# A change to a kernel

A Trainium2 kernel in raw Bass. Each change is traced through the code before it is run; then its result is given, and at the end why.

## The inputs

From the reference program:

~~~python
D_MODEL = 2048
BATCH = 1
SEQ = 512
DEPTH = 1
DEC_BATCH = 8
DEC_SEQ = 4
PAST_LEN = 2048
PAGE_SIZE = 128
D_MIX = D_MODEL
N_GROUPS = 4
D_GROUP = D_MIX // N_GROUPS
HEAD_DIM = 64
N_HEADS_FOX = D_GROUP // HEAD_DIM
N_HEADS_SB = D_GROUP // HEAD_DIM
POOL_WINDOWS = (2, 4, 8, 16)
POOL_MAX = max(POOL_WINDOWS)
POOL_CH = D_GROUP // len(POOL_WINDOWS)
CONV_W = 4
LRU_BLOCKS = 8
LRU_BLOCK_DIM = D_GROUP // LRU_BLOCKS
LRU_C = 8.0
D_FF = 4 * D_MODEL
D_IN = 9 * D_GROUP + N_HEADS_FOX
QBLOCK = 128
FORGET_BIAS = 2.0
EPS = 1e-6
kernel_name = 'hybrid_pool_rglru_fox_stickbreak_step'
~~~

The reference program's inputs, by name, type and shape:

~~~text
x_prompt: float32 [1, 512, 2048]
x_sample: float32 [8, 4, 2048]
cache_fox_kv: float32 [1, 160, 128, 2, 8, 64]
cache_fox_logf: float32 [1, 160, 128, 8]
cache_sb_kv: float32 [1, 160, 128, 2, 8, 64]
state_pool: float32 [1, 8, 15, 512]
state_conv: float32 [1, 8, 3, 512]
state_lru: float32 [1, 8, 512]
page_table: int32 [8, 16]
norm1_g: float32 [1, 2048]
w_in: float32 [1, 2048, 4616]
pool_w: float32 [1, 4, 128, 128]
pool_scale: float32 [1, 512]
conv_w: float32 [1, 4, 512]
conv_b: float32 [1, 512]
lru_wa: float32 [1, 8, 64, 64]
lru_ba: float32 [1, 512]
lru_wx: float32 [1, 8, 64, 64]
lru_bx: float32 [1, 512]
lru_lambda: float32 [1, 512]
fox_bf: float32 [1, 8]
fox_q_g: float32 [1, 64]
fox_k_g: float32 [1, 64]
out_g: float32 [1, 2048]
w_out: float32 [1, 2048, 2048]
norm2_g: float32 [1, 2048]
w_up: float32 [1, 2048, 8192]
w_down: float32 [1, 8192, 2048]
~~~

## The kernel

This version passes the check below. Parts that the changes do not touch are left out, as marked.

~~~python
from contextlib import ExitStack
import numpy as np
import concourse.bass as bass
from concourse import mybir
F32 = mybir.dt.float32
F32R = mybir.dt.float32r
I32 = mybir.dt.int32
ALU = mybir.AluOpType
ACT = mybir.ActivationFunctionType
AX_X = mybir.AxisListType.X
P = 128
D_MODEL, D_GROUP, D_FF = 2048, 512, 8192
SEQ, DEC_BATCH, DEC_SEQ = 512, 8, 4
NEW = DEC_BATCH * DEC_SEQ
TOK = SEQ + NEW
HALF = TOK // 2
# ... lines 17 to 19 left out
PAGE, PAST = 128, 2048
PAGES = PAST // PAGE
POOL_PAGES = 160
HEADS, HEAD_DIM = 8, 64
# ... lines 24 to 37 left out
UP_UNITS, DOWN_UNITS, ROW_PAIRS = 32, 48, 8
UNITS_MLP = UP_UNITS + DOWN_UNITS
HID_SLOTS, RING, RAW = 7, 4, 6
def window(s):
    return 2 * s // 3, 2 * (s + ROW_PAIRS) // 3
HID_LOADS = window(DOWN_UNITS - 1)[1]
FIRST_TILES = window(0)[1]
def user_of(i):
    return max(s for s in range(DOWN_UNITS) if window(s)[0] <= i)
A11, A12, A21, A22 = range(4)
P1, P2, P6, P5, P7, P4, P3 = range(7)
RUN = []
for _v in range(UNITS_MLP):
    RUN += [(_v, P1), (_v - 1, P3)] if _v not in (0, UP_UNITS) else [(_v - 1, P3)] * (_v > 0) + [(_v, P1)]
    RUN += [(_v, _o) for _o in (P2, P6, P5, P7, P4)]
RUN.append((UNITS_MLP - 1, P3))
X_HIGH_AT, X_LOW_AT = {0: P7, 1: P4, 2: P3}, {1: P7, 2: P4, 3: P3}
AT = {_x: _n for _n, _x in enumerate(RUN)}
def depth(v):
    if v < UP_UNITS:
        return D_MODEL // 256
    k0, k1 = window(v - UP_UNITS)
    return k1 - k0
# ... lines 61 to 67 left out
_W = [("norm1", 16), ("norm2", 16), ("out_g", 16), ("pool_scale", 4), ("conv_w", 16), ("conv_b", 4),
      ("ba", 4), ("bx", 4), ("lam", 4), ("fox_q", 1), ("fox_k", 1), ("fox_b", 1), ("head_row", 1)]
PARAM, _at = {}, 0
for _name, _n in _W:
    PARAM[_name] = _at
    _at += _n
N_PARAM = _at
_K = [("ident", P), ("ones", P), ("same_head", P), ("diagonal", P + 1),
      ("two_rows", HEADS), ("pool_rec", GT * POOL_MAX), ("before", P), ("sum_rows", HEADS), ("minus_one", 1)]
CONST, _at = {}, 0
for _name, _n in _K:
    CONST[_name] = _at
    _at += _n
N_CONST = _at
_D = [("fox_new", DEC_BATCH * NEW), ("sb_new", DEC_BATCH * NEW), ("own_head", D_GROUP), ("spread", P),
      ("after", P), ("same_row", P), ("query", DEC_SEQ)]
DCONST, _at = {}, 0
for _name, _n in _D:
    DCONST[_name] = _at
    _at += _n
N_DCONST = _at
# ... lines 89 to 95 stand in the diff
    A_RAW = A_CONST + 8192 + 4096 + 2176
    A_PROJ = A_RAW + 6 * CHUNK * 4
    SLOT = GT * TOK * 4
    A_ACT = A_PROJ + IN_GROUPS * SLOT
    A_END = 229344
    def at(name, shape, dt, offset):
        return nc.alloc_sbuf_tensor_at(name, shape, dt, offset=offset)
    class Region:
        def __init__(self, start, end):
            self.next, self.end = start, end
        def take(self, name, shape, dt=F32):
            size = int(np.prod(shape[1:])) * 4
            t = at(name, shape, dt, self.next)
            self.next += (size + 31) // 32 * 32
            assert self.next <= self.end, (name, self.next, self.end)
            return t
    r = Region(A_CONST, A_CONST + 8192)
    const = r.take("const", [P, N_CONST])
    par = r.take("par", [P, N_PARAM])
    logit = r.take("logit", [HEADS, TOK])
    derived = r.take("derived", [P, 24])
# ... lines 117 to 205 left out
    r = Region(A_PROJ + 8 * SLOT, A_ACT)
    n2_tmp = [r.take(f"n2_tmp{i}", [P, TOK]) for i in range(4)]
    r = Region(A_CONST + 8192, A_RAW)
    sum_tmp = [r.take(f"sum_tmp{i}", [P, TOK]) for i in range(2)]
    HALF_K = KT // 2
    A_N2 = A_PROJ + 8 * SLOT
    A_RES = A_PROJ + 4 * SLOT
    A_LINES = A_N2 + 8192
    A_XOP0 = A_LINES + 3 * HALF * 4
    XOP = 2 * HALF_K * HALF * 4
    A_UP_RAW = A_XOP0 + 2 * XOP
    A_UP_SUM = A_UP_RAW + RAW * 4096
    A_RING = BASE + XOP
    A_XOP6 = A_RING + 3 * 8192
    A_XOP = [A_XOP0, A_XOP0 + XOP, A_PROJ, A_PROJ + XOP, BASE, A_RES, A_XOP6]
    A_HID = A_RES + XOP
    assert A_UP_SUM + 2 * 4096 <= A_END
    x_op = [at(f"x_op{o}", [P, 2, HALF_K, HALF], F32R, A_XOP[o]) for o in range(7)]
    x_dif = {o: at(f"x_dif{o}", [P, HALF_K, HALF], F32, A_XOP[o] + XOP // 2) for o in (P6, P5, P7, P4)}
    up_raw = [at(f"up_raw{i}", [P, 1024], F32, A_UP_RAW + 4096 * i) for i in range(RAW)]
    up_sum = [at(f"up_sum{i}", [P, 1024], F32, A_UP_SUM + 4096 * i) for i in range(2)]
# ... lines 227 to 238 stand in the diff
    down_raw = [at(f"down_raw{i}", [P, 768], F32, DOWN_AT[x]) for i, x in enumerate((5, 0, 3, 4, 6, 7, 1, 2))]
    down_sum = [at(f"down_sum{i}", [P, 768], F32, A_UP_RAW + 3072 * (RAW + i)) for i in range(2)]
    down_ring = [at(f"down_ring{i}", [P, 2, 768], F32R, (A_RING + 6144 * i) if i < RING - 1 else A_N2) for i in range(RING)]
    A_ROWS = A_UP_RAW + 3072 * (RAW + 2)
    A_PAIR = [A_XOP0 + 2 * HID, A_PROJ + 2 * HID, A_ROWS, A_ROWS + 16 * HALF]
    A_PAIR += [A_RES + HID + 16 * HALF * j for j in range(4)]
    assert A_PAIR[3] + 16 * HALF <= A_END and A_PAIR[7] + 16 * HALF <= A_HID + 14 * HALF * 4
    rows = [at(f"rows{j}", [P, 4, HALF], F32, A_PAIR[j]) for j in range(ROW_PAIRS)]
    bank = ctx.enter_context(nc.psum_tensor("bank", [P, 8, 512], F32))
    spare = bank[:, 6:8, 0:HALF]
    def halves(x):
        return x.rearrange("p (h t) -> p h t", h=2)
    def high_of(row):
        return halves(row[:, 0:2 * SPAN])[:, :, 0:HALF]
    def low_a(row):
        return halves(row[:, 0:2 * SPAN])[:, :, HALF:SPAN]
    def low_b(row):
        return halves(row[:, 2 * SPAN:])
    gate_rows = proj[:, U_POOL, GT - 1]
    def turn_bank(n):
        return 4 + (n + 2) % 4
# ... lines 260 to 372 left out
    d_max = sem("d_max")
# ... lines 374 to 381 left out
    d_total = sem("d_total")
# ... lines 383 to 388 left out
    d_y = sem("d_y")
    x_joined = sem("x_joined")
    res_stored = [sem(f"res_stored{i}") for i in range(2)]
    hid_stored = sem("hid_stored")
    rows_loaded = [sem(f"rows_loaded{i}") for i in range(2)]
    first_in = [sem(f"first_in{o}") for o in range(7)]
    class After:
        def __init__(self, s, left):
            self.s, self.left = s, left
        def at(self, n):
            return self.s, self.left + n
    xr_in = [After(s, n) for s, n in zip(wo_loaded + v_first, (16 * KT // 2, 16 * KT // 2, 64, 64))]
    part_in = [After(s, n) for s, n in ((small_in, 5 * 16), (table_in, 16), (signs_in, 16), (early_outs, 4 * 16))]
    raw_in = [After(s, n) for s, n in zip(x_loaded + k_loaded[:2] + w_piece_in[:2], 4 * [16] + 2 * [1024] + 2 * [16])]
    hid_loaded = [After(s, n) for s, n in zip(v_loaded + k_loaded[2:] + [lf_gather], (1024, 1024, 960, 960, 1024, 1024, 144))]
    x_normed, x_mixed, product_done = After(d_shift, 16), After(d_weight, 16), After(d_pt, 16)
    x_op_high, x_op_low = After(f_score, 32), After(s_score, 32)
    s1_made, s2_made, s3_made, s4_made = (After(s, 32) for s in (f_max, f_exp, f_prob, s_prob))
    op_high, op_low = After(f_pt, 32), After(s_pt, 32)
    line_copied, combined = After(f_av, 32), After(s_av, 32)
# ... lines 409 to 415 stand in the diff
        def __init__(self, eng, s):
            self.eng, self.s, self.n = eng, s, 0
        def then(self, ins):
            ins.then_inc(self.s, 1)
            self.n += 1
            return self.n
        def wait(self, n=None):
            self.eng.wait_ge(self.s, self.n if n is None else n)
    ENGINES = 5
    def end_stage(eng, n):
        eng.sem_inc(stage_end, 1)
        eng.wait_ge(stage_end, ENGINES * n)
    def load_chunk(sp, c0, i=0, step=0):
        if not (c0 < 2 and step == 0):
            sp.wait_ge(w_low, c0 - 1 + step * i)
        sp.dma_start(w_raw[c0 % 2][:], weights[bass.ds(c0 - 1 + step * i, 1)].rearrange("a p n -> (a p) n")
                     ).then_inc(w_loaded[c0 % 2], 16)
    def high_part(act, c0, i=0, step=0):
        act.wait_ge(w_loaded[c0 % 2], 16 * (c0 // 2 + 1) + 8 * step * i)
        if c0 == 2 and step == 0:
# ... lines 436 to 438 left out
        nc.scalar.activation(w_hi[c0 % 2][:], w_raw[c0 % 2][:], ACT.Copy).then_inc(w_high, 1)
# ... lines 440 to 447 left out
    def low_part(dve, c0, i=0, step=0):
        dve.wait_ge(w_high, c0 + 1 + step * i)
        nc.vector.tensor_tensor(w_lo[c0 % 2][:], w_raw[c0 % 2][:], w_hi[c0 % 2][:].bitcast(F32),
                                ALU.subtract).then_inc(w_low, 1)
    def products(base, hi, lo, row, begin, end):
        spans = [(0, 0, SPAN), (1, SPAN, SPAN), (2, 2 * SPAN, 2 * THIRD)]
        def high():
            for b, t, n in spans:
                ins = nc.tensor.matmul(bank[:, base + b, 0:n], hi, row[:, t:t + n], start=begin, stop=end)
            return ins
        def low():
            for b, t, _ in spans[:2]:
                ins = nc.tensor.matmul(bank[:, base + b, 0:HALF], lo, row[:, t:t + HALF], start=False, stop=False)
            return ins
        if begin:
            high()
            return low()
        low()
# ... lines 466 to 519 left out
    def copy_extra(act, out, n, done, rows=P):
        act.wait_ge(strips, done)
        b = tile_of(n)
        nc.scalar.activation(out[:, :, 0:EXTRA], bank[0:rows, b:b + 2, HALF:SPAN], ACT.Copy)
        nc.scalar.activation(out[:, :, EXTRA:], halves(bank[0:rows, b + 2, 0:2 * THIRD]), ACT.Copy).then_inc(extra, 1)
# ... lines 525 to 528 left out
    def low_parts(row, src, s):
        x, hi = halves(src), high_of(row).bitcast(F32)
        nc.vector.tensor_tensor(low_a(row), x[:, :, 0:EXTRA], hi[:, :, 0:EXTRA], ALU.subtract)
        nc.vector.tensor_tensor(low_b(row), x[:, :, EXTRA:], hi[:, :, EXTRA:], ALU.subtract).then_inc(s, 1)
    def gained_low(row, src, gain, s):
        x, hi = halves(src), high_of(row).bitcast(F32)
        nc.vector.scalar_tensor_tensor(out=low_a(row), in0=x[:, :, 0:EXTRA], scalar=gain, in1=hi[:, :, 0:EXTRA],
                                       op0=ALU.mult, op1=ALU.subtract)
        nc.vector.scalar_tensor_tensor(out=low_b(row), in0=x[:, :, EXTRA:], scalar=gain, in1=hi[:, :, EXTRA:],
                                       op0=ALU.mult, op1=ALU.subtract).then_inc(s, 1)
    def square_tile(act, src, t, tmp, k0, t0):
        if t >= t0 + 2:
            act.wait_ge(summed, k0 + t - 1)
        elif t0 > 0:
            act.wait_ge(y_low, k0 + t - 1)
        nc.scalar.activation(tmp[t % 2][:], src, ACT.Square).then_inc(squares, 1)
# ... lines 545 to 554 left out
    def group_norm_act(act, own):
        act.wait_ge(d_comb, 2 * DEC_BATCH)
        root(act, own, group_root(0)[:], J_Y, GT)
        for t in range(2 * GT):
# ... lines 559 to 562 left out
            nc.scalar.activation(high_of(y_row(t)), halves(n2_tmp[t % 2][:]), ACT.Copy).then_inc(y_high, 1)
    def sum_square(dve, t, tmp, total, k0, t0):
        dve.wait_ge(squares, k0 + t + 1)
        if t == t0:
            nc.vector.tensor_copy(total[:], tmp[t % 2][:]).then_inc(summed, 1)
        else:
            dve.wait_ge(summed, k0 + t)
            nc.vector.tensor_tensor(total[:], total[:], tmp[t % 2][:], ALU.add).then_inc(summed, 1)
    def group_norm_dve(dve, early_copy):
        def low(t):
            dve.wait_ge(y_high, t + 1)
            low_parts(y_row(t), n2_tmp[t % 2][:], y_low)
        for t in range(2 * GT):
# ... lines 576 to 580 left out
            if t >= 1:
                low(t - 1)
            if t == 2:
                early_copy(LATE[1])
        low(2 * GT - 1)
# ... lines 586 to 623 left out
        before = len(range(i, 4 * UP_UNITS, RAW)) if i < RAW else 0
        return i, 16 * (before + (v - UP_UNITS) // 2 + 1)
    def raw(v, block_):
        i, _ = piece_slot(v, block_)
        return (up_raw if v < UP_UNITS else down_raw)[i][:, 0:P * depth(v)]
    def sums(v, i):
        return (up_sum if v < UP_UNITS else down_sum)[i][:, 0:P * depth(v)]
    def factor(v, o):
        return {P1: raw(v, A11), P2: raw(v, A12), P6: sums(v, 1), P5: sums(v, 0), P7: raw(v, A21), P4: raw(v, A22),
                P3: sums(v, 1)}[o]
    def part_of(n, i):
        u = RUN[n][0]
        return (ring if u < UP_UNITS else down_ring)[n % RING][:, i, 0:P * depth(u)]
    def freed(m):
        v, b = divmod(m, 4)
        return {A11: s3_made.at(v + 1) if v else op_low.at(1), A12: s4_made.at(v + 1), A21: op_low.at(AT.get((v, P7), 0) + 1),
                A22: op_low.at(AT.get((v, P4), 0) + 1)}[b]
    block = ctx.enter_context(nc.Block())
    @block.sync
    def _(sp):
# ... lines 644 to 669 left out
        for c in range(2, C_OUT):
# ... lines 671 to 691 left out
            if c == 24:
                sp.wait_ge(new_lf, 1)
                sp.wait_ge(lf_rows, 1)
                for b in range(DEC_BATCH):
                    r0 = ROWS * (b % 4) + ROWS - HEADS
                    k0 = 4 * PAGE + DEC_SEQ * b
                    sp.dma_start(decay[r0:r0 + HEADS, b // 4, k0:k0 + DEC_SEQ],
# ... lines 699 to 779 left out
        before = {0: (LAST_UP + 1, LAST_UP + 2), 1: (LAST_UP + 4,), 2: (LAST_UP,), 3: (LAST_UP + 1,),
                  6: (LAST_UP + 4, LAST_UP + 5), 7: (LAST_UP + 5, LAST_UP)}
        for v in range(UNITS_MLP):
            for b in (A11, A12, A21, A22) if v < UP_UNITS else (A21, A22, A11, A12) if v < UP_UNITS + 2 else (A11, A21, A12, A22):
# ... lines 784 to 787 left out
                elif v >= UP_UNITS and i in before:
                    for x in before[i]:
                        sp.wait_ge(*freed(x))
                elif v >= UP_UNITS:
                    sp.wait_ge(*product_done.at(AT[UP_UNITS - 1, P4] + 1))
                elif m >= RAW:
                    sp.wait_ge(*freed(m - RAW))
                if v < UP_UNITS:
                    src = w_up[v, b]
                else:
                    k0, k1 = window(v - UP_UNITS)
                    src = w_down[(v - UP_UNITS) % ROW_PAIRS, b][:, P * k0:P * k1]
# ... lines 800 to 807 left out
    def _(pool):
# ... lines 809 to 825 left out
        for g in range(GT):
# ... lines 827 to 856 left out
            nc.gpsimd.tensor_tensor(d[:], d[:], u, ALU.subtract).then_inc(pool_diff, 1)
# ... lines 858 to 866 left out
        def load_values(u):
# ... lines 868 to 877 left out
            for c in range(4) if u else (0, 1):
# ... lines 879 to 881 left out
                elif c == 0:
                    pool.wait_ge(strips, 4 * (C_OUT - 1) + 1)
                for j in range(4):
                    pool.dma_start(v_ring[:, n % V_SLOTS, j],
                                   (fox_v, sb_v)[x][bass.ds(pages[4 * j + c], 1)].rearrange("a p n -> (a p) n")
                                   ).then_inc(v_loaded[c], 16)
        pool.wait_ge(table_in, 16)
        load_values(0)
        pool.wait_ge(strips, 4 * C_OUT)
        nc.gpsimd.memset(c_prompt[:].bitcast(F32), 0.0).then_inc(q_cleared, 1)
        for x in range(2):
            own.then(nc.gpsimd.memset(q_pad[x][:], 0.0))
        own.wait()
        pool.sem_inc(q_cleared, 1)
        pool.wait_ge(v_turned, 5)
        nc.gpsimd.memset(pt_new[:], 0.0).then_inc(q_cleared, 1)
        for u in range(1, 2 * DEC_BATCH):
            load_values(u)
        end_stage(pool, 1)
        for j in range(ROW_PAIRS):
# ... lines 902 to 915 stand in the diff
            else:
                pool.wait_ge(*product_done.at(AT[UP_UNITS + user_of(i - HID_SLOTS), P3] + 1))
            q = i % UP_UNITS
            pool.wait_ge(hid_stored, 16 * (q + 1))
# ... lines 920 to 927 stand in the diff
            if j >= 2:
                pool.wait_ge(rows_loaded[j % 2], 16 * (j // 2))
# ... lines 930 to 950 stand in the diff
    def _(act):
        own = Own(act, act_own)
        def f(out, in_, func, **kw):
            return nc.scalar.activation(out, in_, func, **kw)
        act.wait_ge(par_in, 16)
        act.sem_inc(w_high, 1)
        for q in range(4):
            act.wait_ge(piece_loaded(q), 16)
            f(w_hi[1][:, piece(q)], w_raw[1][:, piece(q)], ACT.Copy).then_inc(piece_high(q)[0], 1)
            act.wait_ge(x_loaded[q], 16)
            for t in range(4 * q, 4 * q + 4):
                f(high_of(x_act[:, t]), halves(x_in[:, t]), ACT.Copy, scale=pcol("norm1", t)).then_inc(a_high, 1)
        def gate_copy():
            act.wait_ge(gate_mm, 1)
            f(halves(gate_rows), spare, ACT.Copy).then_inc(gate_parts, 1)
        def input_squares(q0):
            for q in range(q0, q0 + 2):
                f(x_sq[:, 4 * q:4 * q + 4], x_in[:, 4 * q:4 * q + 4], ACT.Square).then_inc(x_squares, 1)
        def softplus_lam():
            e1 = derived[:, 16:20]
# ... lines 971 to 1000 left out
        def input_scale(g):
# ... lines 1002 to 1004 left out
            f(lr[:], proj[:, G_LRU, g], ACT.Square).then_inc(gelu_in, 1)
# ... lines 1006 to 1008 left out
        def pool_out(g):
            act.wait_ge(src_out, 32)
            act.wait_ge(spare_mm, SPARE["pool", g] + 1)
            f(halves(proj[:, Y_POOL, g]), spare, ACT.Copy, scale=pcol("pool_scale", g)).then_inc(spare_read, 1)
        def head_square(t):
# ... lines 1014 to 1018 left out
            f(sq_tmp[:], proj[:, (FK, FQ)[t // 4], t % 4], ACT.Square).then_inc(head_sq, 1)
# ... lines 1020 to 1031 left out
        for c in range(1, C_OUT):
# ... lines 1033 to 1037 left out
            elif 3 <= c < C_OUT - 1:
# ... lines 1039 to 1045 left out
            if c == 5:
                act.wait_ge(consts_in, 16)
                f(ident_r[:], ident, ACT.Copy)
                f(diagonal_r[:], cc("diagonal", 0, P + 1), ACT.Copy)
                f(two_rows_r[:], cc("two_rows", 0, HEADS), ACT.Copy)
# ... lines 1051 to 1080 left out
        def v_store(n):
            act.wait_ge(v_turned, n + 1)
            x, tt = divmod(n, 5)
            if tt < 4:
                f(v_tok[x][:, tt], bank[:, turn_bank(n)], ACT.Copy).then_inc(v_stored, 1)
            else:
                act.wait_ge(c_ready, x + 1)
                f(v_new[x][0:NEW], bank[0:NEW, turn_bank(n)], ACT.Copy).then_inc(v_stored, 1)
# ... lines 1089 to 1092 left out
        f(c_prompt[0:HEADS], pc[0:HEADS], ACT.Copy).then_inc(v_stored, 1)
# ... lines 1094 to 1111 left out
        def prompt_turned(k):
# ... lines 1113 to 1116 left out
            f(pts[:, 0:n], bank[:, 2, 0:n], ACT.Copy).then_inc(s_ptsb, 1)
# ... lines 1118 to 1123 left out
        def prompt_out(k):
# ... lines 1125 to 1127 left out
            f(proj[o:o + HEAD_DIM, Y_SB, h // 2, P * q:P * q + P], bank[o:o + HEAD_DIM, 3, P:2 * P], ACT.Copy
              ).then_inc(s_y, 1)
        def seq_exp(u):
            act.wait_ge(d_max, u // 2 + 1)
# ... lines 1132 to 1147 left out
        def seq_turned(u):
# ... lines 1149 to 1153 left out
            own.then(f(pt_t[:], bank[:, 5].rearrange("p (j r) -> p j r", j=4), ACT.Copy))
            f(pt_new[0:NEW], bank[0:NEW, 6, 2 * P:3 * P], ACT.Copy).then_inc(d_ptsb, 1)
# ... lines 1156 to 1161 left out
        def early_square(n):
# ... lines 1163 to 1170 left out
            to = y_tmp[:] if r else y_total[:, g]
            f(to[:, 0:TOK - DEC_SEQ], proj[:, y_slot[g], r, 0:TOK - DEC_SEQ], ACT.Square).then_inc(y_part_sq, 1)
        def new_square(g):
            act.wait_ge(d_y, 2 * DEC_BATCH - 1 + g)
            f(y_new[:, g].rearrange("p t r -> p r t"), proj[:, y_slot[g], 0:GT - 1, TOK - DEC_SEQ:], ACT.Square
              ).then_inc(y_part_sq, 1)
        def last_square(g):
            act.wait_ge((f_y, s_y)[g], UNITS)
            f(n2_tmp[g][:], proj[:, y_slot[g], GT - 1], ACT.Square).then_inc(y_part_sq, 1)
# ... lines 1180 to 1221 left out
        def op_high_part(n):
# ... lines 1223 to 1225 left out
            if o in (P1, P2, P4):
                i, count = piece_slot(v, {P1: A11, P2: A12, P4: A22}[o])
                act.wait_ge(*raw_in[i].at(count))
            else:
                act.wait_ge(*{P6: s2_made, P5: s1_made, P7: s3_made, P3: s4_made}[o].at(v + 1))
            f(part_of(n, 0), factor(v, o), ACT.Copy).then_inc(op_high.s, 1)
# ... lines 1232 to 1246 left out
        def op_source(o):
            if o in x_dif:
                return x_dif[o][:]
            k0, h = {P1: (0, 0), P2: (HALF_K, 0), P3: (HALF_K, 1)}[o]
            return x_res[:, k0:k0 + HALF_K, HALF * h:HALF * h + HALF]
        X_READY = {P1: x_normed.at(8), P2: x_normed.at(KT), P6: x_mixed.at(2), P5: x_mixed.at(1), P7: x_mixed.at(3),
                   P4: x_mixed.at(4), P3: x_normed.at(KT)}
        def x_high(o):
            act.wait_ge(*X_READY[o])
            f(x_op[o][:, 0], op_source(o), ACT.Copy).then_inc(x_op_high.s, 1)
        x_high(P1)
        x_high(P2)
        op_high_part(RING - 1)
        x_high(P6)
        x_high(P5)
        def copy_line(v, n, line):
            act.wait_ge(*product_done.at(n + 1))
            if v:
                act.wait_ge(*combined.at(2 * v - (1 if line == ROOT_LINE else 0)))
            f(lines[:, line], bank[:, 4 * (v % 2) + X_BANK, 0:HALF], ACT.Copy).then_inc(line_copied.s, 1)
        def first_relu(v):
            act.wait_ge(*combined.at(2 * v + 1))
# ... lines 1269 to 1286 stand in the diff
            if o == P6:
                copy_line(v, n, MID_LINE)
            if o == P7:
                copy_line(v, n, TOP_LINE)
            if n + RING < len(RUN):
                op_high_part(n + RING)
            if n in X_HIGH_AT:
                x_high(X_HIGH_AT[n])
            if o == P4 and v < UP_UNITS:
                first_relu(v)
# ... lines 1297 to 1304 stand in the diff
        v = nc.vector
        dve.sem_inc(evac, 3)
        dve.sem_inc(extra, 1)
        dve.wait_ge(par_in, 16)
        dve.wait_ge(w_loaded[0], 16)
        v.tensor_tensor(w_gate[:], w_raw[0][:, 0:KT * ROWS].rearrange("p (k n) -> p k n", k=KT),
                        par[:, PARAM["norm1"]:PARAM["norm1"] + KT].rearrange("p (k n) -> p k n", n=1)
                        .to_broadcast([P, KT, ROWS]), ALU.mult).then_inc(w_low, 1)
        for q in range(4):
            dve.wait_ge(*piece_high(q))
            v.tensor_tensor(w_lo[1][:, piece(q)], w_raw[1][:, piece(q)], w_hi[1][:, piece(q)].bitcast(F32), ALU.subtract
                            ).then_inc(piece_low(q)[0], 1)
            for t in range(4 * q, 4 * q + 4):
                dve.wait_ge(a_high, t + 1)
                gained_low(x_act[:, t], x_in[:, t], pcol("norm1", t), a_low)
        def input_sums(first, end):
            for q in range(first, end):
                dve.wait_ge(x_squares, q + 1)
                if q >= 2:
                    dve.wait_ge(x_folds, q - 1)
# ... lines 1325 to 1344 left out
        def forget_sum():
            low = sq_tmp[0:HEADS]
            dve.wait_ge(scaled, 1)
            own.then(v.tensor_scalar(low, logit[:], par[0:HEADS, PARAM["fox_b"]:PARAM["fox_b"] + 1], 0.0,
# ... lines 1349 to 1351 left out
            v.tensor_tensor(logit[:], low, rs_tmp[0:HEADS], ALU.subtract).then_inc(new_lf, 1)
# ... lines 1353 to 1400 left out
        def recurrence(g):
# ... lines 1402 to 1421 left out
            def row(t):
                return t[:].rearrange("p b t -> p (b t)")
            own.then(v.tensor_tensor_scan(row(seq_h), row(seq_a), row(seq_u), 0.0, ALU.mult, ALU.add))
# ... lines 1425 to 1468 left out
        for c in range(1, C_OUT):
# ... lines 1470 to 1473 left out
            elif c == 2:
# ... lines 1475 to 1478 left out
            elif c + 1 < C_OUT:
# ... lines 1480 to 1531 left out
        v.tensor_tensor_scan(pc[0:HEADS], ones[0:HEADS, 0:1].to_broadcast([HEADS, SEQ]), logit[:, 0:SEQ], 0.0,
                             ALU.mult, ALU.subtract).then_inc(c_ready, 1)
# ... lines 1534 to 1536 left out
        v.tensor_tensor(c_prompt[HEAD_DIM:], pc[0:HEADS], c_prompt[0:HEADS].bitcast(F32), ALU.subtract).then_inc(c_ready, 1)
# ... lines 1538 to 1554 left out
        def prompt_sums(i):
# ... lines 1556 to 1563 left out
            v.tensor_tensor(a, z, pc[:, 0:n], ALU.subtract).then_inc(s_diff, 1)
# ... lines 1565 to 1571 left out
        def seq_max(u):
# ... lines 1573 to 1578 left out
            v.tensor_scalar(dstat[:, 3:4], dstat[:, 2:3], -1.0, None, ALU.mult).then_inc(d_max, 1)
# ... lines 1580 to 1582 left out
        def seq_sums(u):
# ... lines 1584 to 1592 left out
            own.then(v.tensor_tensor(d_p[:, 0:SEQ], bank[:, 4], d_r[:, 0:SEQ], ALU.subtract))
            v.tensor_tensor(d_p[:, SEQ:], bank[:, 5, 0:NEW], d_r[:, SEQ:], ALU.subtract).then_inc(d_diff, 1)
# ... lines 1595 to 1604 left out
        def seq_scale(u):
            if u % 2 == 0:
                dve.wait_ge(d_total, u // 2 + 1)
# ... lines 1608 to 1709 left out
        def op_low_part(n):
            u, o = RUN[n]
            dve.wait_ge(*op_high.at(n + 1))
            v.tensor_tensor(part_of(n, 1), factor(u, o), part_of(n, 0).bitcast(F32), ALU.subtract).then_inc(op_low.s, 1)
# ... lines 1714 to 1716 left out
        def sum_1(u):
            if u:
                dve.wait_ge(*op_low.at(AT[u - 1, P5] + 1))
# ... lines 1720 to 1722 left out
        def sum_2(u):
            if u:
                dve.wait_ge(*op_low.at(AT[u - 1, P3] + 1))
            raw_here(u, A11)
            dve.wait_ge(*s1_made.at(u + 1))
            v.tensor_tensor(sums(u, 1), sums(u, 0), raw(u, A11), ALU.subtract).then_inc(s2_made.s, 1)
        def sum_3(u):
            dve.wait_ge(*s1_made.at(u + 1))
            raw_here(u, A11)
            v.tensor_tensor(raw(u, A21), raw(u, A11), raw(u, A21), ALU.subtract).then_inc(s3_made.s, 1)
        def sum_4(u):
            dve.wait_ge(*op_low.at(AT[u, P6] + 1))
            raw_here(u, A12)
            dve.wait_ge(*s2_made.at(u + 1))
            v.tensor_tensor(sums(u, 1), raw(u, A12), sums(u, 1), ALU.subtract).then_inc(s4_made.s, 1)
# ... lines 1738 to 1766 left out
        def mixed(o, a, b):
            v.tensor_tensor(x_dif[o][:], a, b, ALU.subtract).then_inc(x_mixed.s, 1)
        def x_low(o, src):
            dve.wait_ge(*x_op_high.at(o + 1))
            v.tensor_tensor(x_op[o][:, 1], src, x_op[o][:, 0].bitcast(F32), ALU.subtract).then_inc(x_op_low.s, 1)
        for t in range(HALF_K + 3):
            normed_row(t)
        x_low(P1, quarter(0, 0))
# ... lines 1775 to 1777 left out
        mixed(P5, quarter(0, 1), quarter(0, 0))
        x_low(P2, quarter(1, 0))
        op_low_part(RING - 1)
        dve.wait_ge(*x_mixed.at(1))
        mixed(P6, quarter(1, 1), x_dif[P5][:])
        mixed(P7, quarter(1, 1), quarter(0, 1))
        dve.wait_ge(*x_mixed.at(3))
        dve.wait_ge(*x_op_low.at(1))
        mixed(P4, quarter(1, 0), x_dif[P6][:])
        x_low(P6, x_dif[P6][:])
        x_low(P5, x_dif[P5][:])
        def first_ends(u):
            dve.wait_ge(*line_copied.at(3 * u + 3))
            if 1 <= u <= UP_UNITS:
                dve.wait_ge(*a_squared.at(u))
            elif u > UP_UNITS:
                dve.wait_ge(*a_joined.at(u - UP_UNITS))
            v.tensor_tensor(ends_a[:], lines[:, ROOT_LINE:TOP_LINE + 1:2], banks(u, 0), ALU.add
                            ).then_inc(combined.s, 1)
        def second_ends(u):
            dve.wait_ge(*product_done.at(AT[u, P3] + 1))
            if 1 <= u <= UP_UNITS:
                dve.wait_ge(*b_squared.at(2 * u))
                dve.wait_ge(*hid_first.at(2 * u))
            elif u > UP_UNITS:
# ... lines 1803 to 1819 stand in the diff
            if s < ROW_PAIRS:
                dve.wait_ge(rows_loaded[j % 2], 16 * (j // 2 + 1))
            else:
                dve.wait_ge(*a_joined.at(s - ROW_PAIRS + 1))
            dve.wait_ge(*combined.at(2 * u + 1))
            v.tensor_tensor(rows[j][:, 0:4:3], rows[j][:, 0:4:3], ends_a[:], ALU.add).then_inc(a_joined.s, 1)
        def join_b(u):
            s = u - UP_UNITS
            j = s % ROW_PAIRS
            if s >= ROW_PAIRS:
                dve.wait_ge(*b_joined.at(s - ROW_PAIRS + 1))
            dve.wait_ge(*combined.at(2 * u + 2))
            v.tensor_tensor(rows[j][:, 1:3], rows[j][:, 1:3], ends_b[:], ALU.add).then_inc(b_joined.s, 1)
        for n, (u, o) in enumerate(RUN):
            if o == P7:
                first_ends(u)
            if o == P3:
                second_ends(u)
            if n in X_LOW_AT:
                x_low(X_LOW_AT[n], x_dif[X_LOW_AT[n]][:] if X_LOW_AT[n] in x_dif else quarter(1, 1))
            if n + RING < len(RUN):
                op_low_part(n + RING)
            if o == P1:
                sum_4(u)
            if o == P2 and 1 <= u <= UP_UNITS:
# ... lines 1845 to 1852 stand in the diff
                {P6: sum_1, P5: sum_2, P7: sum_3}[o](u + 1)
        join_b(UNITS_MLP - 1)
    @block.tensor
    def _(pe):
        mm = nc.tensor.matmul
        pe.sem_inc(strips, 4)
        def gate_products(q):
            pe.wait_ge(x_loaded[q], 16)
            for t in range(4):
                for h in range(2):
                    ins = mm(spare[ROWS * t:ROWS * t + ROWS, h], w_gate[:, 4 * q + t],
                             x_in[:, 4 * q + t, h * HALF:h * HALF + HALF], start=(q == 0), stop=(q == 3))
            if q == 3:
                ins.then_inc(gate_mm, 1)
        def first_products(q):
            hi = w_hi[1][:].rearrange("p (k n) -> p k n", k=KT)
            lo = w_lo[1][:].rearrange("p (k n) -> p k n", k=KT)
            pe.wait_ge(*piece_low(q))
            for t in range(4 * q, 4 * q + 4):
                pe.wait_ge(a_low, t + 1)
# ... lines 1873 to 1985 left out
        def turn(k, x):
# ... lines 1987 to 1989 left out
            elif k >= 1:
# ... lines 1991 to 2051 left out
        def seq_stat(u):
            pe.wait_ge(d_max, u // 2 + 1)
            pe.wait_ge(d_prob, u + 1)
            nc.tensor.transpose(bank[0:1, 4, 0:P], dstat[:, 3:4], ident).then_inc(d_stat, 1)
        def seq_sum(u):
            pe.wait_ge(d_part, u // 2 + 1)
            mm(bank[:, 4, 202:203], dc("same_row", 0, P), dstat[:, 7:8], start=True, stop=True).then_inc(d_total, 1)
# ... lines 2059 to 2079 left out
        def early_product(i, part_):
            t, h = divmod(i, 2)
            if part_ == 0:
# ... lines 2083 to 2086 left out
                elif i >= 1:
# ... lines 2088 to 2156 left out
        mean_square()
        BANK = {P1: X_BANK, P2: 0, P6: X_BANK, P5: 1, P7: X_BANK, P4: 2, P3: 1}
        def product(n):
            u, o = RUN[n]
            pe.wait_ge(*op_high.at(n + 1))
            if o == P1 and u >= 2:
                pe.wait_ge(*line_copied.at(3 * (u - 1)))
            if o in (P2, P5, P4) and u >= 2:
                pe.wait_ge(*combined.at(2 * (u - 1)))
            if o == P6:
                pe.wait_ge(*line_copied.at(3 * u + 1))
            if o == P7:
                pe.wait_ge(*line_copied.at(3 * u + 2))
            if o == P3:
                pe.wait_ge(*combined.at(2 * u + 1))
            if u == 0:
                pe.wait_ge(*x_op_high.at(o + 1))
            k0 = window(u - UP_UNITS)[0] if u >= UP_UNITS else 0
            out = bank[:, 4 * (u % 2) + BANK[o], 0:HALF]
            first, last = o in (P1, P2, P5, P4), depth(u) - 1
            def operand(k):
# ... lines 2178 to 2190 stand in the diff
                pe.wait_ge(*x_op_low.at(o + 1))
            for k in range(depth(u)):
                mm(out, part_of(n, 0)[:, P * k:P * k + P], operand(k)[:, 1], start=False, stop=False, skip_group_check=True)
            pe.wait_ge(*op_low.at(n + 1))
            for k in range(depth(u)):
                ins = mm(out, part_of(n, 1)[:, P * k:P * k + P], operand(k)[:, 0], start=False, stop=(k == last),
                         skip_group_check=True)
            ins.then_inc(product_done.s, 1)
        for n in range(len(RUN)):
            product(n)
    ctx.close()
def constants():
    c = np.zeros((P, N_CONST), np.float32)
    def put(name, a):
        c[:, CONST[name]:CONST[name] + a.shape[1]] = a
    i, j = np.indices((P, P))
    put("ident", (i == j).astype(np.float32))
    put("ones", np.ones((P, P), np.float32))
    put("same_head", (i // HEAD_DIM == j // HEAD_DIM).astype(np.float32))
    row, key = np.indices((P, P + 1))
    put("diagonal", np.where(key <= row, 0, MASKED).astype(np.float32))
# ... lines 2212 to 2214 left out
    row, h = np.indices((P, HEADS))
    put("two_rows", (row % HEAD_DIM == h).astype(np.float32))
# ... lines 2217 to 2220 left out
    row, b, k = np.indices((P, DEC_BATCH, NEW))
    query = row % DEC_SEQ
    mine = (k // DEC_SEQ == b) & (row // ROWS == 3)
    put_d("fox_new", np.where(mine & (k % DEC_SEQ <= query), 0, MASKED).astype(np.float32).reshape(P, -1))
    put_d("sb_new", np.where(mine & (k % DEC_SEQ < query), 0, MASKED).astype(np.float32).reshape(P, -1))
    row, c_ = np.indices((P, D_GROUP))
    put_d("own_head", (row % ROWS // DEC_SEQ == c_ // HEAD_DIM).astype(np.float32))
# ... lines 2228 to 2233 left out
    row, t = np.indices((P, DEC_SEQ))
    put_d("query", (row % DEC_SEQ == t).astype(np.float32))
    return c, d
def kernel(**inputs):
# ... lines 2238 to 2251 left out
    w_up = a["w_up"][0].reshape(2, 8, P, 32, 2, P).transpose(3, 4, 0, 2, 1, 5).reshape(32, 4, P, -1)
    down = a["w_down"][0].reshape(32, 2, P, 8, 2, P).transpose(3, 4, 1, 2, 0, 5)
    w_down = down[:, :, :, :, np.arange(HID_LOADS) % 32].reshape(8, 4, P, -1)
# ... lines 2255 to 2282 left out
    arrays = {
        "xT": feature_major(x, 1), "w_forget": w_forget, "weights": weights, "w_early": tiles(w_out[:2 * D_GROUP])[list(EARLY_TILES)], "params": params, "consts": consts,
        "dconsts": dconsts,
        "pool_w": a["pool_w"][0].transpose(1, 0, 2),
        "lru_w": np.stack([block_diagonal(a["lru_wa"][0]), block_diagonal(a["lru_wx"][0])], axis=1),
        "state_pool": feature_major(a["state_pool"][0], 2), "state_conv": feature_major(a["state_conv"][0], 2),
        "state_lru": feature_major(a["state_lru"][0], 1),
        "fox_k": fox_k, "fox_v": fox_v, "sb_k": sb_k, "sb_v": sb_v,
        "logf_cache": a["cache_fox_logf"][0].transpose(0, 2, 1).reshape(-1, PAGE),
        "page_rows": np.repeat(table.reshape(2, 4, 4, 4).transpose(1, 2, 0, 3).reshape(16, 8), HEADS, axis=0),
        "page_ids": table.reshape(1, -1), "w_up": w_up, "w_down": w_down,
    }
    arrays = {k: np.ascontiguousarray(v) for k, v in arrays.items()}
    shapes = {
        "y_out": (ROW_PAIRS, P, 4, HALF), "kv_out": (3, P, GT, TOK), "sv_prompt": (P, GT, D_GROUP), "sv_new": (NEW, D_GROUP),
        "logf_out": (HEADS, TOK),
        "pool_p": (P, GT, POOL_MAX - 1), "conv_p": (P, GT, CONV_W - 1), "lru_p": (P, GT),
        "pool_s": (P, GT, DEC_BATCH, POOL_MAX - 1), "conv_s": (P, GT, DEC_BATCH, CONV_W - 1),
        "lru_s": (P, GT, DEC_BATCH),
    }
    nc = bacc.Bacc("TRN2", target_bir_lowering=False, num_devices=1)
    args = {k: nc.dram_tensor(k, v.shape, mybir.dt.from_np(v.dtype), kind="ExternalInput").ap() for k, v in arrays.items()}
# ... lines 2305 to 2311 stand in the diff
        y = np.swapaxes(y, 0, 1)
        return np.moveaxis(y.reshape((-1,) + y.shape[2:]), 0, -1)
    y = got["y_out"].reshape(8, P, 2, 2, HALF).transpose(3, 4, 0, 2, 1).reshape(TOK, D_MODEL)
    kv = [tokens_major(got["kv_out"][i]).reshape(TOK, HEADS, HEAD_DIM) for i in range(3)]
    sv = np.concatenate([got["sv_prompt"].transpose(1, 0, 2).reshape(SEQ, D_GROUP), got["sv_new"]])
    kv.append(sv.reshape(TOK, HEADS, HEAD_DIM))
    fox, sb = np.stack(kv[:2], axis=1), np.stack(kv[2:], axis=1)
    logf = got["logf_out"].T
    def new(v):
        return v[SEQ:].reshape((1, DEC_BATCH, DEC_SEQ) + v.shape[1:])
    return (y[:SEQ].reshape(1, SEQ, D_MODEL), y[SEQ:].reshape(DEC_BATCH, DEC_SEQ, D_MODEL),
            fox[None, None, :SEQ], logf[None, None, :SEQ], sb[None, None, :SEQ],
            tokens_major(got["pool_p"])[None, None], tokens_major(got["conv_p"])[None, None],
            tokens_major(got["lru_p"])[None, None],
            new(fox), new(logf), new(sb),
            tokens_major(got["pool_s"])[None], tokens_major(got["conv_s"])[None], tokens_major(got["lru_s"])[None])
~~~

## The check

Each version is built for the chip and then run in the instruction-level simulator with its race detector on. The run must end, and the outputs must be finite and agree with the reference within bounds. A version can fail by a data race, a semaphore race, a deadlock, NaN or inf, wrong values, a read of memory that it has not written, or a refusal by the build. The simulator fills memory that was never written with NaN and refuses most reads of bytes that still belong to an earlier tile. The race detector takes semaphore waits and drains, with what follows from them, as order. Queue order serves between TensorE's matmuls and transposes, except in the row-tile case below; on another engine it does not order a compute instruction's write after an earlier compute instruction's read, whatever the distance. It also counts as data races, when nothing orders them, two engines on one PSUM bank and 32-partition quadrant, reads included; two matmuls from different row tiles of one tiling mode into one bank and quadrant; and two Pool instructions in which different Q7 cores both read or both write the same 16 partitions, the cores being counted from each operand's start partition. A wait on an engine's compute instruction covers its earlier compute instructions. Most reads of SBUF or PSUM bytes last written under another tensor's name are refused, padding included.

## Change 1, to the kernel above

~~~diff
--- before.py
+++ after.py
@@ -89,7 +89,7 @@
 def build_step(nc, xT, w_forget, weights, w_early, params, consts, dconsts, pool_w, lru_w, state_pool,
                state_conv, state_lru, fox_k, fox_v, sb_k, sb_v, logf_cache, page_rows, page_ids,
                y_out, kv_out, sv_prompt, sv_new, logf_out, pool_p, conv_p, lru_p, pool_s, conv_s, lru_s, part,
-               w_up, w_down, res, hid_parts):
+               w_up, w_down, res, hid_early, hid_parts):
     ctx = ExitStack()
     BASE = 16512
     A_CONST = BASE
@@ -227,12 +227,11 @@
     A_SLOT = [A_RING, A_RING + 8192, A_RING + 2 * 8192, A_N2]
     ring = [at(f"ring{i}", [P, 2, 1024], F32R, A_SLOT[i]) for i in range(RING)]
     lines = at("lines", [P, 3, HALF], F32, A_LINES)
-    hid_out = at("hid_out", [P, 7, 2, HALF], F32R, A_HID)
-    hid_h, hid_f = hid_out[:, :, 0], hid_out[:, :, 1].bitcast(F32)
+    hid_f = [at(f"hid_f{i}", [P, 7, HALF], F32, A_HID + 7 * HALF * 4 * i) for i in range(2)]
     ends_b = at("ends_b", [P, 2, HALF], F32, A_HID + 14 * HALF * 4)
     ends_a = at("ends_a", [P, 2, HALF], F32, A_XOP6 + XOP)
     HID = 14 * HALF * 4
-    hid_in = [at(f"hid_in{o}", [P, n, HID_SLOTS, 2, HALF], F32R, a)
+    hid_in = [at(f"hid_in{o}", [P, n, 2, HID_SLOTS, HALF], F32R, a)
               for o, n, a in ((P1, 2, A_XOP0), (P6, 2, A_PROJ), (P7, 1, BASE), (P4, 1, A_RES), (P3, 1, A_XOP6))]
     IN_AT = {P1: (0, 0), P2: (0, 1), P6: (1, 0), P5: (1, 1), P7: (2, 0), P4: (3, 0), P3: (4, 0)}
     DOWN_AT = [A_UP_RAW + 3072 * i for i in range(RAW)] + [A_RING + 3072 * i for i in (6, 7)]
@@ -409,7 +408,7 @@
     a_relu, a_squared = After(s_ln, 32), After(s_diff, 32)
     b_relu, b_squared = After(d_ln, 8), After(d_diff, 8)
     hid_first, hid_second, hid_mixed = (After(s, 8) for s in (d_stat, d_top, d_part))
-    hid_high, hid_ready = After(d_total, 8), After(d_max, 8)
+    hid_hi, hid_lo = After(d_total, 8), After(d_max, 8)
     a_joined, b_joined = After(d_own, 16), After(d_prob, 16)
     n_outs = [0]
     class Own:
@@ -902,14 +901,21 @@
             pool.wait_ge(added, 2 * j + 2)
             pool.dma_start(res[j], x_res[:, 2 * j:2 * j + 2].rearrange("p i n -> p (i n)")).then_inc(res_stored[j // 7], 16)
         def store_hidden(u):
-            pool.wait_ge(*hid_ready.at(u + 1))
-            pool.dma_start(hid_parts[u], hid_out[:].bitcast(F32)).then_inc(hid_stored, 16)
+            pool.wait_ge(*hid_mixed.at(u + 1))
+            to = hid_early[:, :, u].rearrange("o p n -> p o n") if u < FIRST_TILES else hid_parts[u - FIRST_TILES]
+            pool.dma_start(to, hid_f[u % 2][:]).then_inc(hid_stored, 16)
         LAST = UP_UNITS - 1
         def load_first(o):
             r, a = IN_AT[o]
+            pool.wait_ge(hid_stored, 16 * FIRST_TILES)
             pool.wait_ge(*product_done.at(AT[LAST, o] + 1))
-            pool.dma_start(hid_in[r][:, a, 0:FIRST_TILES].bitcast(F32),
-                           hid_parts[0:FIRST_TILES, :, o].rearrange("q p i n -> p q i n")).then_inc(first_in[o], 16)
+            pool.dma_start(hid_in[r][:, a, 1, 0:FIRST_TILES].bitcast(F32), hid_early[o]).then_inc(first_in[o], 16)
+        def low_first(o):
+            r, a = IN_AT[o]
+            pool.wait_ge(*hid_hi.at(o + 1))
+            low = hid_in[r][:, a, 1, 0:FIRST_TILES]
+            nc.gpsimd.tensor_tensor(low, low.bitcast(F32), hid_in[r][:, a, 0, 0:FIRST_TILES].bitcast(F32), ALU.subtract
+                                    ).then_inc(hid_lo.s, 1)
         def load_hidden(i):
             if i < HID_SLOTS:
                 pool.wait_ge(*product_done.at(AT[LAST, P3] + 1))
@@ -920,8 +926,17 @@
             for o in (P1, P6, P7, P4, P3):
                 r, _ = IN_AT[o]
                 n = 2 if o in (P1, P6) else 1
-                pool.dma_start(hid_in[r][:, :, i % HID_SLOTS].bitcast(F32), hid_parts[q, :, o:o + n]
-                               ).then_inc(hid_loaded[i % HID_SLOTS].s, 16)
+                if q < FIRST_TILES:
+                    row = hid_early[o:o + n, :, q].rearrange("o p n -> p o n")
+                else:
+                    row = hid_parts[q - FIRST_TILES, :, o:o + n]
+                pool.dma_start(hid_in[r][:, :, 1, i % HID_SLOTS].bitcast(F32), row).then_inc(hid_loaded[i % HID_SLOTS].s, 16)
+        def low_hidden(i):
+            pool.wait_ge(*hid_hi.at(7 + 5 * (i - FIRST_TILES + 1)))
+            for r in range(5):
+                low = hid_in[r][:, :, 1, i % HID_SLOTS]
+                nc.gpsimd.tensor_tensor(low, low.bitcast(F32), hid_in[r][:, :, 0, i % HID_SLOTS].bitcast(F32), ALU.subtract
+                                        ).then_inc(hid_lo.s, 1)
         def load_rows(j):
             pool.wait_ge(res_stored[0], 16 * 7)
             pool.wait_ge(res_stored[1], 16)
@@ -930,21 +945,26 @@
             pool.dma_start(rows[j][:].rearrange("p b n -> p (b n)"), res[j]).then_inc(rows_loaded[j % 2], 16)
         for u in range(LAST - 1):
             store_hidden(u)
-        for o in (P1, P2, P6, P5):
+        for o in range(7):
             load_first(o)
-        store_hidden(LAST - 1)
-        for o in (P7, P4, P3):
-            load_first(o)
+            if o >= 2:
+                low_first(o - 2)
         load_rows(0)
         load_hidden(FIRST_TILES)
+        low_first(P4)
+        low_first(P3)
+        store_hidden(LAST - 1)
+        low_hidden(FIRST_TILES)
+        store_hidden(LAST)
         load_rows(1)
-        store_hidden(LAST)
         load_hidden(FIRST_TILES + 1)
+        low_hidden(FIRST_TILES + 1)
         load_rows(2)
         load_rows(3)
         pool.wait_ge(hid_stored, 16 * UP_UNITS)
         for i in range(HID_SLOTS, HID_LOADS):
             load_hidden(i)
+            low_hidden(i)
             if i - HID_SLOTS < 4:
                 load_rows(i - HID_SLOTS + 4)
     @block.scalar
@@ -1269,18 +1289,28 @@
             f(ends_a[:], ends_a[:], ACT.Relu).then_inc(a_relu.s, 1)
         def first_squares(v):
             act.wait_ge(*a_relu.at(v + 1))
-            if v:
-                act.wait_ge(hid_stored, 16 * v)
-            f(hid_f[:, 0:7:6], ends_a[:], ACT.Square).then_inc(a_squared.s, 1)
+            if v >= 2:
+                act.wait_ge(hid_stored, 16 * (v - 1))
+            f(hid_f[v % 2][:, 0:7:6], ends_a[:], ACT.Square).then_inc(a_squared.s, 1)
         def second_squares(v):
             act.wait_ge(*combined.at(2 * v + 2))
             f(ends_b[:], ends_b[:], ACT.Relu).then_inc(b_relu.s, 1)
             act.wait_ge(*b_relu.at(v + 1))
-            f(hid_f[:, P2], ends_b[:, 1], ACT.Square).then_inc(b_squared.s, 1)
+            f(hid_f[v % 2][:, P2], ends_b[:, 1], ACT.Square).then_inc(b_squared.s, 1)
             f(ends_b[:, 0], ends_b[:, 0], ACT.Square).then_inc(b_squared.s, 1)
-        def hidden_high(v):
-            act.wait_ge(*hid_mixed.at(v + 1))
-            f(hid_h, hid_f, ACT.Copy).then_inc(hid_high.s, 1)
+        def high_first(o):
+            r, a = IN_AT[o]
+            act.wait_ge(first_in[o], 16)
+            f(hid_in[r][:, a, 0, 0:FIRST_TILES], hid_in[r][:, a, 1, 0:FIRST_TILES].bitcast(F32), ACT.Copy).then_inc(hid_hi.s, 1)
+        def high_hidden(i):
+            act.wait_ge(*hid_loaded[i % HID_SLOTS].at(80 * ((i + HID_SLOTS - FIRST_TILES) // HID_SLOTS)))
+            for r in range(5):
+                f(hid_in[r][:, :, 0, i % HID_SLOTS], hid_in[r][:, :, 1, i % HID_SLOTS].bitcast(F32), ACT.Copy
+                  ).then_inc(hid_hi.s, 1)
+        HIGH_FIRST = {AT[UP_UNITS - 1, o] + 3: o for o in range(7)}
+        HIGH_HIDDEN = {AT[UP_UNITS, P4] + 1: FIRST_TILES, AT[UP_UNITS + 1, P5]: FIRST_TILES + 1}
+        for i in range(HID_SLOTS, HID_LOADS):
+            HIGH_HIDDEN[AT[UP_UNITS + user_of(i - HID_SLOTS), P3] + 3] = i
         for n, (v, o) in enumerate(RUN):
             if o == P1:
                 copy_line(v, n, ROOT_LINE)
@@ -1297,8 +1327,10 @@
             if o == P3 and v < UP_UNITS:
                 first_squares(v)
                 second_squares(v)
-            if o == P6 and 1 <= v <= UP_UNITS:
-                hidden_high(v - 1)
+            if n in HIGH_FIRST:
+                high_first(HIGH_FIRST[n])
+            if n in HIGH_HIDDEN:
+                high_hidden(HIGH_HIDDEN[n])
     @block.vector
     def _(dve):
         own = Own(dve, dve_own)
@@ -1803,17 +1835,15 @@
                 dve.wait_ge(*b_joined.at(u - UP_UNITS))
             v.tensor_tensor(ends_b[:], lines[:, MID_LINE:TOP_LINE + 1], banks(u, 1), ALU.add).then_inc(combined.s, 1)
         def mix_hidden(u):
+            hf = hid_f[u % 2]
             dve.wait_ge(*a_squared.at(u + 1))
             dve.wait_ge(*b_squared.at(2 * u + 2))
-            v.tensor_tensor(hid_f[:, P5], ends_b[:, 0], hid_f[:, P1], ALU.subtract).then_inc(hid_first.s, 1)
-            v.tensor_tensor(hid_f[:, P7], hid_f[:, P3], ends_b[:, 0], ALU.subtract).then_inc(hid_first.s, 1)
+            v.tensor_tensor(hf[:, P5], ends_b[:, 0], hf[:, P1], ALU.subtract).then_inc(hid_first.s, 1)
+            v.tensor_tensor(hf[:, P7], hf[:, P3], ends_b[:, 0], ALU.subtract).then_inc(hid_first.s, 1)
             dve.wait_ge(*hid_first.at(2 * u + 1))
-            v.tensor_tensor(hid_f[:, P6], hid_f[:, P3], hid_f[:, P5], ALU.subtract).then_inc(hid_second.s, 1)
+            v.tensor_tensor(hf[:, P6], hf[:, P3], hf[:, P5], ALU.subtract).then_inc(hid_second.s, 1)
             dve.wait_ge(*hid_second.at(u + 1))
-            v.tensor_tensor(hid_f[:, P4], hid_f[:, P2], hid_f[:, P6], ALU.subtract).then_inc(hid_mixed.s, 1)
-        def hidden_low(u):
-            dve.wait_ge(*hid_high.at(u + 1))
-            v.tensor_tensor(hid_f, hid_f, hid_h.bitcast(F32), ALU.subtract).then_inc(hid_ready.s, 1)
+            v.tensor_tensor(hf[:, P4], hf[:, P2], hf[:, P6], ALU.subtract).then_inc(hid_mixed.s, 1)
         def join_a(u):
             s = u - UP_UNITS
             j = s % ROW_PAIRS
@@ -1845,8 +1875,6 @@
                 mix_hidden(u - 1)
             if o == P2 and u > UP_UNITS:
                 join_b(u - 1)
-            if o == P5 and 1 <= u <= UP_UNITS:
-                hidden_low(u - 1)
             if o == P4 and u >= UP_UNITS:
                 join_a(u)
             if u + 1 < UNITS_MLP and o in (P6, P5, P7):
@@ -2178,13 +2206,12 @@
                 if u < UP_UNITS:
                     return x_op[o][:, :, k]
                 r, a = IN_AT[o]
-                return hid_in[r][:, a, (k0 + k) % HID_SLOTS]
+                return hid_in[r][:, a, :, (k0 + k) % HID_SLOTS]
+            if u == UP_UNITS:
+                pe.wait_ge(*hid_lo.at(o + 1))
+            elif u > UP_UNITS and o == P1:
+                pe.wait_ge(*hid_lo.at(7 + 5 * (k0 + depth(u) - FIRST_TILES)))
             for k in range(depth(u)):
-                i = k0 + k
-                if u == UP_UNITS and k == 0:
-                    pe.wait_ge(first_in[o], 16)
-                if u > UP_UNITS and o == P1 and i >= FIRST_TILES:
-                    pe.wait_ge(*hid_loaded[i % HID_SLOTS].at(80 * ((i + HID_SLOTS - FIRST_TILES) // HID_SLOTS)))
                 cols = slice(P * k, P * k + P)
                 mm(out, part_of(n, 0)[:, cols], operand(k)[:, 0], start=(first and k == 0), stop=False, skip_group_check=True)
             if u == 0:
@@ -2305,7 +2332,8 @@
     args |= {k: nc.dram_tensor(k, s, F32, kind="ExternalOutput").ap() for k, s in shapes.items()}
     args["part"] = nc.dram_tensor("part", (P, KT, TOK), F32, kind="Internal").ap()
     args["res"] = nc.dram_tensor("res", (ROW_PAIRS, P, 4 * HALF), F32, kind="Internal").ap()
-    args["hid_parts"] = nc.dram_tensor("hid_parts", (UP_UNITS, P, 7, 2, HALF), F32, kind="Internal").ap()
+    args["hid_early"] = nc.dram_tensor("hid_early", (7, P, FIRST_TILES, HALF), F32, kind="Internal").ap()
+    args["hid_parts"] = nc.dram_tensor("hid_parts", (UP_UNITS - FIRST_TILES, P, 7, HALF), F32, kind="Internal").ap()
     build_step(nc, **args)
     got = run_bass_kernel_spmd(nc, [arrays], core_ids=[0]).results[0]
     def tokens_major(y):
~~~

### Trace

**Step 1, hunks in order.**
- Signature: adds `hid_early`.
- SBUF: `hid_out` becomes `hid_f[0]`, `hid_f[1]` ([P,7,HALF] each). `hid_in` moves its pair axis ahead of the slot axis.
- Semaphores: `hid_high`/`hid_ready` are renamed `hid_hi`/`hid_lo`, on `d_total` and `d_max`, base 8.
- Pool: `store_hidden` waits `hid_mixed` and stores raw values. `load_first`/`load_hidden` fill half 1. `low_first`/`low_hidden` subtract in place. The order of calls changes.
- ACT: `first_squares` waits for one store fewer. `high_first`/`high_hidden` write half 0, at places set by `HIGH_FIRST`/`HIGH_HIDDEN`.
- DVE: `mix_hidden` takes `hid_f[u % 2]`, and `hidden_low` goes.
- PE: `operand` uses the new axis order. Waits on `first_in` and `hid_loaded` become waits on `hid_lo`.
- DRAM: `hid_early` (7,P,5,HALF) and `hid_parts` (27,P,7,HALF).

**Step 2, space and shapes.** HALF = 272. Each `hid_f` takes 7·272·4 = 7616 B, and two take 15232 B, exactly up to `ends_b` at `A_HID + 14 * HALF * 4`. The size of `hid_in` is unchanged. FIRST_TILES = 16//3 = 5 and HID_LOADS = 110//3 = 36. Loads 32 to 35 have q = 0 to 3, which come from `hid_early`; q = 5 to 31 index `hid_parts` 0 to 26. `hid_early[:, :, u]` rearranged to p,o,n matches [P,7,272]. All indices are in bounds.

**Step 3, do early loads overwrite live operands?** XOP = 17408 B. In `hid_in` for P1/P2, a=0 covers bytes 0 to 15232, inside `x_op0`. a=1 starts at 15232, touching the tail of `x_op0` and then `x_op1`. `load_first(P2)` waits for product (31,P2), and matmuls complete in program order, so (31,P1) has finished too. P6/P5 are alike. P7, P4 and P3 each lie within their own operand. Half 0 is written only after `first_in[o]`, so it follows the same product.

**Step 4, Pool subtraction.** `low` is read and written at the same addresses by one instruction, in SBUF, with the same start partition every time, so each Q7 core keeps its own partitions. `hid_hi` orders ACT's write of half 0 before the read. PE waits on `hid_lo`. Reuse of a slot waits for the user's last product. For i=7, user_of(0)=1, so the load follows (33,P3), and `high_hidden(7)` follows `hid_loaded[0]` at 80·(9//7)=80. These are closed.

**Step 5, stores with two buffers.** `first_squares(v)` waits `hid_stored` ≥ 16·(v-1). Which stores may be in flight then? At v=2 it waits for 16, meant as store 0. Store 1 is issued after `hid_mixed` for unit 1, which needs `first_squares(1)`, and that has no `hid_stored` wait. So stores 0 and 1 can be in flight together, both adding to `hid_stored`. At v=16 the wait is 240, while stores 14 and 15 can both be open.

The Trainium skill's page "DMA: Bandwidth & Descriptors" says completion is not FIFO and that two DMAs in flight on one semaphore can meet a count meant for the first. No line between the two stores on Pool waits for the earlier one. The removed `16 * v` wait used to leave only one open. Here a wait can be met by different increments, and a write of `hid_f[v % 2]` may pass store v-2. This is a real fault, open to chance in its timing. `load_first`'s wait for 80 is harmless: before store 29, stores 0 to 27 were already awaited, given a clean count.

**Step 6, the first seven operands: does the ring of ACT, Pool and PE move?** With A = AT[31,P1], RUN gives A (31,P1), A+1 (30,P3), A+2 P2, A+3 P6, A+4 P5, A+5 P7, A+6 P4, A+7 (31,P3), A+8 (32,P1), A+9 P2, A+10 P6, A+11 P5, A+12 P7, A+13 P4. `high_first` runs on ACT at A+3 (P1), A+5 (P2), A+6 (P6), A+7 (P5), A+8 (P7), A+9 (P4), A+10 (P3).

At A+8, ACT first runs `copy_line`, which needs product (32,P1), hence `hid_lo` 1. `high_first(P1)` was at A+3, and Pool's `low_first(0)` comes after `load_first(2)`. That moves. At A+10, copying MID needs `hid_lo` 3, from `high_first(P6)` at A+6. It moves. At A+12, TOP needs `hid_lo` 5, from A+8. It also moves.

**Step 7, load 5 in unit 33.** What stands after (32,P4)? For `_v` = 33 RUN adds `[(_v, P1), (_v - 1, P3)]`, so A+14 is (33,P1) and A+15 is (32,P3). `HIGH_HIDDEN` has `AT[UP_UNITS, P4] + 1: FIRST_TILES`, so `high_hidden(5)` stands in iteration n = A+14.

In that iteration ACT first meets `if o == P1: copy_line(v, n, ROOT_LINE)`, whose first line is `act.wait_ge(*product_done.at(n + 1))`. Each product adds one, so this asks for the product of A+14 itself, (33,P1).

On PE that product has `elif u > UP_UNITS and o == P1: pe.wait_ge(*hid_lo.at(7 + 5 * (k0 + depth(u) - FIRST_TILES)))`. window(1) = (0, 18//3) = (0,6), so k0=0 and depth is 6, giving `hid_lo` ≥ 12 above its base.

Pool's `low_first` calls make 7. The next five come from `low_hidden(5)`, which first waits `hid_hi.at(7 + 5 * 1)` = 12. ACT's `high_first` calls make 7 of those, and the other five come only from `high_hidden(5)`, at the end of ACT's iteration A+14, behind `copy_line`.

**Step 8, can anything break the ring?** `hid_lo` has its base at 8 on `d_max`, and its printed increments are only those two functions. `hid_hi` has only the two ACT functions. ACT issues in program order, so `high_hidden(5)` cannot pass the semaphore wait in `copy_line`. ACT waits for PE's (33,P1), PE waits for Pool's `low_hidden(5)`, and Pool waits for ACT. No count is off by one: product n leaves n+1, and `copy_line` asks for n+1.

**Step 9, later loads, briefly.** `high_hidden(6)` at (33,P5) precedes its first user: window(3) = (2,8), first met at (35,P1). Load 7 is also due by (35,P1), and its high part is at AT[33,P3]+3 = (34,P5), earlier. Only load 5 stands on its own consumer's iteration.

**Step 10, weighing.** Two faults are found. The shared count on `hid_stored` lets a wait be met by either of two stores, depending on completion timing. The cycle at (33,P1) holds on every schedule, since none of its waits can be met another way. By certainty the stop ranks first, and the semaphore race is the nearest rival because it sits as early as unit 2. The expected result is a run that does not end, with ACT, PE and Pool waiting on each other at the second down unit.

Verdict before the run: it deadlocks (chance of passing: 3 in 100).

### Result

The version failed with a semaphore race.

~~~text
SemaphoreRace: Activation (I-7015) waits for semaphore $246 hid_stored >= 16, which can be met by Pool (I-4953) (incremented it to 16) and also by Pool (I-4955) (incremented it to 32): on hardware the wait may pass after either.
~~~

## Trying a fix

Step 5 found it: the wait is `first_squares(2)`, and I-4953 and I-4955 are stores 0 and 1. Each store must follow its predecessor's count, supplied on Pool to cover every `hid_stored` wait. Step 7's cycle needs `high_hidden(5)` one iteration earlier.

~~~diff
--- before.py
+++ after.py
@@ -903,4 +903,6 @@
         def store_hidden(u):
             pool.wait_ge(*hid_mixed.at(u + 1))
+            if u:
+                pool.wait_ge(hid_stored, 16 * u)
             to = hid_early[:, :, u].rearrange("o p n -> p o n") if u < FIRST_TILES else hid_parts[u - FIRST_TILES]
             pool.dma_start(to, hid_f[u % 2][:]).then_inc(hid_stored, 16)
@@ -1309,5 +1311,5 @@
                   ).then_inc(hid_hi.s, 1)
         HIGH_FIRST = {AT[UP_UNITS - 1, o] + 3: o for o in range(7)}
-        HIGH_HIDDEN = {AT[UP_UNITS, P4] + 1: FIRST_TILES, AT[UP_UNITS + 1, P5]: FIRST_TILES + 1}
+        HIGH_HIDDEN = {AT[UP_UNITS, P4]: FIRST_TILES, AT[UP_UNITS + 1, P5]: FIRST_TILES + 1}
         for i in range(HID_SLOTS, HID_LOADS):
             HIGH_HIDDEN[AT[UP_UNITS + user_of(i - HID_SLOTS), P3] + 3] = i
~~~

Store u now starts after 16·u, so its increments follow those any smaller wait counted; both buffers stay. `high_hidden(5)` moves to the end of iteration (32,P4), ahead of `copy_line` for (33,P1). Its load needs product (31,P3) and `hid_hi` 5, both supplied earlier, so no new cycle appears. Remaining risk lies in left-out guards over the reused space and in code past unit 2 that the stopped run never reached. Chance of passing: 82 in 100.

The patched version passed the check.

The run passed, so both hunks together satisfy the checker; neither was run alone, and the patched version was not run on a chip. The Pool wait cures the ambiguous count. It gives up two stores in flight together, while squares may still overlap the preceding store. A separate semaphore for each buffer would also serve, with its other waits recounted. That the cycle would have hung was never shown by a run.

## Why change 1 failed

A wait for at least a count on a semaphore shared by DMAs, where nothing earlier already shows that count, is sound only if each increment that it does not count is ordered after the wait or after the increments it counts. The Trainium skill's page "DMA: Bandwidth & Descriptors" supports this for DMAs: each DMA engine posts its own +1, so the early engines of a later DMA can fill the count meant for an earlier one. In the passing kernel, `act.wait_ge(hid_stored, 16 * v)` kept only one store open.

For the second hunk the rule is that an engine must issue the work its consumer needs before it waits for that consumer.

On a chip squares of unit 2 may overwrite `hid_f[0]` while store 0 still reads it, and wrong activations could reach `hid_early` (not run).

The trace in hindsight. Step 5 found the cause, with the right wait and stores. The error is in step 10: "By certainty the stop ranks first". It ranked the race lower because it depends on completion timing. Step 5's "open to chance in its timing" holds for a chip, but the checker judges missing order, not a lucky schedule. The ambiguous wait stands at unit 2, while the cycle stands at (33,P1), thirty-one units later. Step 10 itself noted "as early as unit 2" and did not use it.

Step 9 also slipped on a number, without effect on the verdict: window(3) is (2, 22//3) = (2,7), and (2,8) is window(4). Load 6 is first met at (35,P1) as it says, but load 7 is first met at (36,P1), not (35,P1); its high part at (34,P5) is early enough either way.

The cycle of steps 7 and 8 holds on recount.

To carry over. When a second buffer relaxes a wait on a DMA semaphore, check whether two DMAs adding to it can now be open at once. If they can, the wait does not count the later one, nothing earlier already shows that count, and nothing orders the later one's increments after the wait or after those it counts, the checker reports a semaphore race, and a deadlock later in the run is then not reached.
